# A change to a kernel

A Trainium2 kernel in raw Bass. Each change is traced through the code before it is run; then its result is given, and at the end why.

## The inputs

From the reference program:

~~~python
D_MODEL = 1024
BATCH = 1
SEQ = 512
DEPTH = 1
HEAD_DIM = 64
ATT_WIDTH = D_MODEL // 2
RWKV_WIDTH = D_MODEL - ATT_WIDTH
ATT_HEADS = ATT_WIDTH // HEAD_DIM
RWKV_HEADS = RWKV_WIDTH // HEAD_DIM
MIX_WIDTH = ATT_WIDTH + RWKV_WIDTH
DILATED_PATTERNS = ((128, 1), (512, 4), (2048, 16))
DECAY_LORA = 64
AAA_LORA = 64
GATE_LORA = 128
SHIFT_WIDTH = 3 * RWKV_WIDTH + DECAY_LORA + AAA_LORA + GATE_LORA
IN_WIDTH = 3 * ATT_WIDTH + SHIFT_WIDTH
PEER_N_KEYS = 128
PEER_N_EXPERTS = PEER_N_KEYS * PEER_N_KEYS
PEER_HEADS = 8
PEER_KEY_DIM = 256
PEER_TOPK = 16
PEER_TOKEN_BLOCK = 128
NORM_EPS = 1e-6
LNX_EPS = 64e-5
MASK_VALUE = -1e30
RET_W = 3 * D_MODEL // 8
RET_HEADS = RET_W // HEAD_DIM
HGRN_W = 3 * D_MODEL // 8
HGRN_HEADS = HGRN_W // HEAD_DIM
HGRN_DK = HEAD_DIM
GLA_W = D_MODEL // 4
GLA_HEADS = GLA_W // HEAD_DIM
GLA_DK = HEAD_DIM // 2
GLA_QK = GLA_HEADS * GLA_DK
GLA_GATE_RANK = 16
GLA_TAU = 16.0
D_MIX = RET_W + HGRN_W + GLA_W
CHUNK = 64
ROPE_BASE = 10000.0
def setup_inputs(seed=0):
    out = dict(first_inputs(seed))
    for name, value in second_inputs(seed + 1).items():
        if name != "x":
            out[name + "_2"] = value
    return out
def setup_inputs(seed=0):
    import zlib
    import numpy as np
    out = dict(_drawn_inputs(seed))
    spreads = {}
    factors = {'norm1_g': 4.017,
     'q_norm_g': 8.0,
     'k_norm_g': 8.0,
     'w_decay_up': 6.894,
     'k_k': 3.93,
     'k_a': 3.237,
     'lnx_g': 8.0,
     'lnx_b': 8.0,
     'norm2_g': 8.0,
     'peer_w_query': 3.061,
     'peer_sub_keys1': 3.006,
     'peer_sub_keys2': 3.229,
     'peer_u': 3.38,
     'peer_v': 3.004,
     'norm_mix_2': 5.812,
     'norm_ffn_2': 6.405,
     'ret_norm_2': 8.0,
     'hgrn_norm_2': 8.0,
     'gla_ba_2': 8.0,
     'gla_norm_2': 8.0,
     'router_group_b_2': 8.0,
     'router_expert_b_2': 34.868,
     'norm_final_2': 8.861}
    for name, (base, spread) in spreads.items():
        noise = np.random.default_rng([zlib.crc32(name.encode()), seed]).standard_normal(out[name].shape)
        drawn = base * np.exp(spread * noise) if base else spread * noise
        out[name] = jnp.asarray(drawn.astype(out[name].dtype))
    for name, factor in factors.items():
        out[name] = (out[name] * factor).astype(out[name].dtype)
    return out
~~~

## The kernel

This version passes the check below. Parts that the changes do not touch are left out, as marked.

~~~python
from contextlib import ExitStack
import math
import numpy as np
import concourse.bass as bass
from concourse import mybir
ALU = mybir.AluOpType
ACT = mybir.ActivationFunctionType
AX = mybir.AxisListType
F32 = mybir.dt.float32
F32R = mybir.dt.float32r
I32 = mybir.dt.int32
U32 = mybir.dt.uint32
P = 128
S = 512
TT = S // P
D = 1024
KD = D // P
HD = 64
NEG_LOG_DECAY = math.exp(-0.5)
N_KEYS, PEER_HEADS, TOPK = 128, 8, 16
HK = PEER_HEADS * TOPK
N_EXPERTS, N_GROUPS, PER_GROUP, D_EXPERT = 32, 4, 8, 256
NR = N_GROUPS + N_EXPERTS
MOE_T = 64
MOE_EXTRA = 16
MOE_PAIRS = (N_EXPERTS + MOE_EXTRA) // 2
MOE_PLAIN = N_EXPERTS - MOE_EXTRA
# ... lines 28 to 45 left out
RC = 64
# ... lines 47 to 55 left out
    half = {m: ((r // (2 * m) == c // (2 * m)) & (r % (2 * m) < m) & (c % (2 * m) >= m)) for m in LEVELS}
# ... lines 57 to 73 left out
    bias = np.stack([logs - slope * masked for slope in slopes])
# ... lines 75 to 94 left out
    own = np.where(e < MOE_PLAIN, e, 2 * e - MOE_PLAIN) * MOE_T
    answer = 2 * (np.arange(TT)[None, :, None] * P + r[:, :, None]) + np.arange(2)[None, None, :] - NO_ROW
    row = lambda a: np.broadcast_to(a, (P, len(a)))
# ... lines 98 to 105 left out
        self.bank = [ctx.enter_context(nc.psum_tensor(f"bank{i}", [P, S], F32)) for i in range(8)]
# ... lines 107 to 110 left out
    def sems(self, ctx, *names):
        held = ExitStack()
        found = []
        for name in names:
            n = self.names[name] = self.names.get(name, 0) + 1
            found.append(held.enter_context(self.nc.semaphore(name if n == 1 else f"{name}_{n}")))
        ctx.callback(self.retire, found, held)
        return found if len(found) > 1 else found[0]
# ... lines 119 to 135 left out
        at = VEC_AT[name][0]
# ... lines 137 to 152 left out
        self.core, self.items, self.issued = core, items, 0
# ... lines 154 to 157 left out
    def view(self, i):
        n = self.items[i].shape[1]
        return self.slots[:, i % RING, 0:KD * n].rearrange("p (k n) -> p k n", k=KD)
# ... lines 161 to 169 left out
    def arrived(self, pe, i):
        pe.wait_ge(self.loaded[i % RING], 16 * (i // RING + 1))
def repeat(ap, n):
    return ap.unsqueeze(2).to_broadcast([ap.shape[0], ap.shape[1], n])
def tiled(ap, n):
    return ap.unsqueeze(1).to_broadcast([ap.shape[0], n, ap.shape[1]])
def allocate(core):
    nc = core.nc
    core.x = core.sb("x", [P, KD, S])
    core.vec = core.sb("vec", [P, NVEC])
    core.ident = core.sb("ident", [P, P])
    core.ones = core.sb("ones", [P, P])
    core.headones = core.sb("headones", [P, P])
    core.mod = core.sb("mod", [P, 12 * KD])
    core.gain = core.sb("gain", [P, 4 * KD])
    core.root = core.sb("root", [P, S])
    core.h_rows = nc.dram_tensor("h_rows_kept", (S, D), F32, kind="Internal").ap()
    core.x_kept = nc.dram_tensor("x_kept", (P, KD * S), F32, kind="Internal").ap()
    core.cond_kept = nc.dram_tensor("cond_kept", (1, D), F32, kind="Internal").ap()
    core.answered = nc.dram_tensor("answered", (2 * S, D), F32, kind="Internal").ap()
def tiles_of(core, first, plan):
    found = []
    for i, (kind, evac) in enumerate(plan):
# ... lines 193 to 201 left out
        self.core, self.at, self.conds = core, {}, [None, core.sb("cond_2", [P, D], ctx=st)[:, :]]
        self.dotted, self.added = core.sems(st, "mod_dotted", "mod_added")
# ... lines 204 to 210 left out
        to, loaded, _, other = self.at[n]
# ... lines 212 to 223 left out
        rows, loaded, count, _ = self.at[n]
        if f == 0:
            dve.wait_ge(loaded, count)
        row = rows[:, f * D:f * D + D]
# ... lines 228 to 230 left out
        core = self.core
        dve.wait_ge(self.dotted, hi)
        at = VEC_AT["ada_b"][0]
# ... lines 234 to 242 left out
class LaterModulation:
    FIRST, LAST, PLACES = 64, 96, 3
    AT = [14 + 13 * j // 8 for j in range(32)]
    def __init__(self, core, st):
        self.core, self.made = core, 0
        flat_x = core.x[:, :, :].rearrange("p k t -> p (k t)")
        self.x, self.rows, self.cond = flat_x, [flat_x[:, i * D:i * D + D] for i in range(self.PLACES)], flat_x[:, self.PLACES * D:(self.PLACES + 1) * D]
        self.kept, self.back, self.cond_loaded, self.dotted, self.added = core.sems(st, "x_kept", "x_back", "cond_loaded", "later_dotted", "later_added")
# ... lines 251 to 282 left out
        row = self.rows[j % self.PLACES]
# ... lines 284 to 287 left out
        core, lo, hi = self.core, self.FIRST, self.LAST
        at = VEC_AT["ada_b"][0]
# ... lines 290 to 294 left out
def stage_first(core, zr, qk, v, h, m, bias, bias_loaded):
    nc, ring, x, bank = core.nc, core.ring, core.x, core.bank
    PLAN = [("qk", 0, 4), ("qk", 4, 4), ("z", 12, 2), ("z", 0, 4), ("z", 4, 4), ("z", 8, 4), ("v", 0, 4)]
# ... lines 298 to 310 left out
    gain, shift, rms = core.gain[:, 0:8], core.mod[:, 0:8], core.root
# ... lines 312 to 314 left out
        own = core.sb("mod_rows", [P, 2, 2 * D], ctx=st)
# ... lines 316 to 325 left out
        in_loaded, c_loaded, c2_loaded, c_squashed, squared, summed, logged, inverted, scaled, shifted = core.sems(
            st, "in_loaded", "c_loaded", "c2_loaded", "c_squashed", "squared", "norm_summed", "logged", "inverted", "norm_scaled", "shifted")
        x_loaded, w_first = core.sems(st, "x_loaded0", "x_loaded1"), core.sems(st, "w_first0", "w_first1")
        r_upper, r_split, w_upper, w_split, chunk_used, bank_full = core.sems(
            st, "r_upper", "r_split", "w_upper", "w_split", "chunk_used", "bank_full")
# ... lines 331 to 563 left out
def stage_project(core, first, plan, rhs, only_dve=False, norm=None, root=None, router=None, ahead=None, later=None, rest=None):
    nc, ring = core.nc, core.ring
# ... lines 566 to 568 left out
    ROWS = 3
# ... lines 570 to 575 left out
        r_upper, r_split, w_upper, w_split, chunk_used, act_emptied, dve_emptied = core.sems(
            st, "r_upper", "r_split", "w_upper", "w_split", "chunk_used", "act_emptied", "dve_emptied")
        low_summed, high_summed = core.sems(st, "low_rows_summed", "high_rows_summed")
        bank_full, scaled, shifted, squared, summed, logged = core.sems(st, "bank_full", "norm_scaled", "shifted", "squared", "norm_summed", "logged")
# ... lines 580 to 753 left out
    def evac(eng, psum, f):
        d = dest(f)
        if eng.engine == mybir.EngineType.Activation:
            return eng.activation(d, psum, ACT.Copy)
        return eng.tensor_copy(d, psum)
# ... lines 759 to 764 left out
def stage_attention(core, qk, v, att, m, bias, bias_loaded):
    nc, bank = core.nc, core.bank
# ... lines 767 to 769 left out
    N, PAIR = len(UNITS), 2 * TT
# ... lines 771 to 776 left out
        scored, biased, topped, raised, turned, copied, mixed, inverse, scaled, out_turned, stored, cond_kept = core.sems(
            st, "scored", "biased", "topped", "raised", "turned", "copied", "att_mixed", "inverse", "scaled", "out_turned", "stored", "cond_kept")
# ... lines 779 to 899 left out
    for name, src in (("w_in", "w_in"), ("w_in2", "w_in_2"), ("w_out", "w_out"),
                      ("w_out2", "w_out_2"), ("w_query", "peer_w_query"), ("g_up", "g_up"), ("wa2", "gla_wa2_2")):
# ... lines 902 to 917 left out
        core = Core(nc, dram, ctx)
# ... lines 919 to 925 left out
        core.ring = WeightRing(core, [in1[i] for i in IN1_ORDER] + cuts(dram["w_out"], [512] * 2)
                               + cuts(dram["w_query"], [512] * 4) + [in2[i] for i in IN2_ORDER] + [None]
                               + cuts(dram["w_out2"], [512] * 2))
# ... lines 929 to 933 left out
def first_block(core, first, mixed):
    with ExitStack() as held:
        m = Modulation(core, held)
        with ExitStack() as st:
            zr = core.sb("zr", [P, 14, S], ctx=st)
            with ExitStack() as s2:
                qk = core.sb("qk", [P, KD, S], ctx=s2)
                v = core.sb("v", [P, TT, S], ctx=s2)
                bias, bias_loaded = attention_bias(core, s2)
# ... lines 943 to 947 left out
def stage_rwkv(core, zr, mixed, m):
    nc = core.nc
    R, K, V = 0, 4, 8
# ... lines 951 to 957 left out
def stage_rwkv_scan(core, zr, sig, a, kk, sel, restart, mixed, m):
    nc, bank = core.nc, core.bank
    R, K, V = 0, 4, 8
    ROUNDS, NC, NL = 8, S // RC, len(RLEVELS)
# ... lines 962 to 966 left out
    with ExitStack() as st:
# ... lines 968 to 973 left out
        work = core.sb("rwkv_work", [P, 21, S], ctx=st)
        lent = core.ring.slots[:, :, :].rearrange("p r (j t) -> p (r j) t", t=S)
        own = [work[:, i, :] for i in range(21)]
# ... lines 977 to 981 left out
        ahat, y0, u_sb, states, gain = own[14:19]
# ... lines 983 to 997 left out
        unit_bank = lambda u: bank[4 + u % 4]
# ... lines 999 to 1015 left out
        units = lambda ap: ap.rearrange("p (u t) -> p u t", t=RC)
# ... lines 1017 to 1041 left out
        with nc.Block() as block:
# ... lines 1043 to 1065 left out
            def _(dve):
# ... lines 1067 to 1111 left out
                def level(n, l, h):
# ... lines 1113 to 1118 left out
                    ps = compact(z_bank[h][:, 0:2 * RC], m).rearrange("p (i b) w -> p i b w", i=TT)
# ... lines 1120 to 1305 left out
            def _(act):
# ... lines 1307 to 1336 left out
                def raise_unit(u):
                    act.wait_ge(unit_full, u + 1)
                    act.activation(rates_of_unit(u), unit_bank(u)[:, :], ACT.Tanh, scale=0.5,
                                   bias=half_bias[:, u % 2, 4 * (u // 2 % 2) + u // 4:4 * (u // 2 % 2) + u // 4 + 1]).then_inc(unit_raised, 1)
# ... lines 1341 to 1414 left out
            def _(pe):
                def turn(n, j):
                    f = pair_of(n)
                    src = (zr[:, V + f, :], alpha, beta, kappa)[j]
# ... lines 1419 to 1584 left out
                def sum_squares(f, ps):
                    pe.wait_ge(squared, f + 1)
                    pe.matmul(ps[:, :], core.headones[:, :], rstd[f], start=True, stop=True).then_inc(sq_summed, 1)
                def side(i):
# ... lines 1589 to 1601 left out
                    ps = side_bank((what, f))
                    if what == "sum":
                        sum_squares(f, ps)
                    elif what == "bonus":
                        pe.wait_ge(weighed, f + 1)
                        pe.matmul(ps[:, :], core.headones[:, :], bonus[f], start=True, stop=True).then_inc(b_summed, 1)
                    else:
# ... lines 1609 to 1611 left out
                        pe.matmul(ps[:, :], g_up[:, f * P:f * P + P], gate_in, start=True, stop=True).then_inc(g_full, 1)
# ... lines 1613 to 1625 left out
def stage_residual(core, first, src, gate, router=None, later=None):
    x = core.x
    def evac(half):
        def f(eng, psum, t):
            k = 4 * half + t
# ... lines 1631 to 1637 stand in the diff
    def __init__(self, core, st, sc, idx, gates, scratch, iota):
        self.sc, self.idx, self.gates, self.iota = sc, idx, gates, iota
# ... lines 1640 to 1646 stand in the diff
        small = lambda i: scratch[:, 3, 2 * TOPK * i:2 * TOPK * (i + 1)].rearrange("p (a k) -> p a k", a=2)
        self.val, self.atf, self.partf, self.key = [small(i) for i in range(4)]
        self.best, self.expert, self.near = [scratch[:, 3, i * TOPK:(i + 1) * TOPK] for i in (8, 9, 10)]
        self.at = core.sb("topk_at", [P, 2, TOPK], U32, ctx=st)
        self.pos = core.sb("topk_pos", [P, TOPK], U32, ctx=st)
        self.part = core.sb("topk_part", [P, 2, TOPK], U32, ctx=st)
        self.den = core.sb("gate_den", [P, 1], ctx=st)
    def part_of_head(self, dve, g, part):
        t, h = divmod(g, PEER_HEADS)
        mine = slice(h * TOPK, h * TOPK + TOPK)
        def do(ins):
            self.steps += 1
            ins.then_inc(self.step, 1)
        def settled():
            dve.wait_ge(self.step, self.steps)
        def gated():
            settled()
            dve.sem_inc(self.gate, 1)
        def first_max(values, v):
            gated()
            for r in range(len(v)):
                do(dve.max(v[r][:, 0:8], values[r]))
        def without(values, v, others):
            gated()
            for r in range(len(v)):
                do(dve.match_replace(others[r], v[r][:, 0:8], values[r], self.LOWEST))
        def first_places(values, v, where):
            gated()
            for r in range(len(v)):
                do(dve.max_index(where[r][:, 0:8], v[r][:, 0:8], values[r]))
        def second_max(others, v):
            gated()
            for r in range(len(v)):
                do(dve.max(v[r][:, 8:16], others[r]))
        def second_places(others, v, where):
            gated()
# ... lines 1683 to 1700 stand in the diff
            second_places(two(self.rest), two(self.val), two(self.at))
        elif part == 6:
            settled()
            do(dve.tensor_tensor(self.cand.rearrange("p (a b) -> p a b", a=TOPK), self.val[:, 0, :].unsqueeze(2).to_broadcast(square),
                                 self.val[:, 1, :].unsqueeze(1).to_broadcast(square), ALU.add))
            do(dve.tensor_copy(self.atf, self.at[:, :, :]))
# ... lines 1707 to 1735 left out
        elif part == 15:
# ... lines 1737 to 1740 left out
            settled()
            dve.tensor_copy(self.idx[:, t, mine], self.expert).then_inc(self.head_ready, 1)
            dve.tensor_scalar(self.gates[:, t, mine], self.near, self.den[:, :], None, ALU.mult).then_inc(self.head_ready, 1)
    def raised(self, act, g):
        act.wait_ge(self.near_ready, g + 1)
        act.activation(self.near, self.near, ACT.Exp).then_inc(self.near_raised, 1)
# ... lines 1747 to 1753 stand in the diff
        units += [q3(tile), s3(tile - 1)]
    units += [s3(2 * PEER_HEADS - 1)] + [("turn", 1, g) for g in range(2)]
    return units, early
def stage_peer(core, first, mixed):
    nc, bank, x, ring = core.nc, core.bank, core.x, core.ring
    h2 = mixed
    DEPTH, AHEAD = 8, 2
    OWN, LENT = 7, 2
    SWITCH = 17 * OWN
    HEADS = TT * PEER_HEADS
    N = TT * HK
    ROWS_AT = (84, 94)
    gate2 = core.mod[:, 40:48]
    gain, shift = core.gain[:, 8:16], core.mod[:, 24:32]
    units, EARLY = query_units()
    at_unit = {unit: u for u, unit in enumerate(units)}
    NB, PARTS = 6, 8
    unit_bank = lambda u: bank[2 + u % NB]
# ... lines 1772 to 1776 left out
    scored = lambda g: at_unit[("s0", g // 2, 0)] if g < PEER_HEADS else at_unit[("s3", 2 * (g % PEER_HEADS) + 1, 0)]
# ... lines 1778 to 1781 left out
    with ExitStack() as st:
        idx = core.sb("expert_idx", [P, TT, HK], U32, ctx=st)
        gates = core.sb("expert_gate", [P, TT, HK], ctx=st)
        keys = core.sb("peer_keys", [P, 2 * N_KEYS], ctx=st)
        iota = core.sb("iota16", [P, TOPK], ctx=st)
        scratch = core.sb("topk_scratch", [P, 4, S], ctx=st)
        own = core.sb("expert_rows", [P, OWN, 2 * D], ctx=st)
        hN = core.sb("h_rows", [P, 2, D], ctx=st)
        sc = core.sb("peer_scores", [P, TT, 2 * PEER_HEADS, N_KEYS], ctx=st)
        qa = core.sb("first_queries", [P, 2, 4, P], ctx=st)
        qb = core.sb("later_queries", [P, 2, S - P], ctx=st)
        dot, act_out, weight = [core.sb(name, [P, DEPTH], ctx=st) for name in ("expert_dot", "expert_act", "expert_weight")]
        diag = core.sb("diagonals", [P, DEPTH, P], ctx=st)
        lent = ring.slots[:, (first + 2) % RING, :].rearrange("p (j d) -> p j d", j=LENT)
# ... lines 1796 to 1801 stand in the diff
         act_emptied, squared, summed, rooted, gelu_loaded, row_turned, row_copied) = core.sems(st, *names)
        topk = TopKeys(core, st, sc, idx, gates, scratch, iota)
        squares = lambda t: hN[:, t % 2, :].rearrange("p (k c) -> p k c", k=KD)
        total = bank[6]
        stretches = (slice(0, P), slice(P, S))
        def dest(u):
# ... lines 1808 to 1813 stand in the diff
                return sc[:, 0, :, :].rearrange("p (a h) n -> p a h n", a=2)[:, :, 2 * i:2 * i + 2, :]
            if kind == "q3":
                return qb[:, i % 2, :]
            return sc[:, 1:TT, i % 2 * PEER_HEADS + i // 2, :]
# ... lines 1818 to 1823 stand in the diff
                return ps[:, 0:S - P]
# ... lines 1825 to 1830 stand in the diff
                core.clear_used(sp)
                sp.dma_start(keys[:, :], core.dram["keys"]).then_inc(keys_loaded, 16)
                sp.dma_start(iota[:, :], core.dram["iota16"]).then_inc(iota_loaded, 16)
                ring.load(sp, first + 5)
                sp.wait_ge(keys_loaded, 16)
# ... lines 1836 to 1843 stand in the diff
                        pool.wait_ge(slot_free, earlier[n] + 1)
                    elif j >= OWN:
                        pool.wait_ge(ring.used, first + 3)
                    pool.sem_inc(pool_gate, 1)
                    pool.indirect_dma_start(rows[j], None, core.dram["uv"],
                                            bass.IndirectOffsetOnAxis(idx[:, t, column:column + 1], 0)).then_inc(arrived[j], 16)
                pool.wait_ge(pool_gate, N)
            @block.vector
            def _(dve):
                def invert_block(t):
                    dve.wait_ge(rooted, t + 1)
                    dve.reciprocal(core.root[:, t * P:t * P + P], core.root[:, t * P:t * P + P])
                def add_block(t):
                    for k in range(KD):
                        if k % 4 == 0:
                            dve.wait_ge(y_turned, 2 * t + k // 4 + 1)
# ... lines 1860 to 1874 stand in the diff
                        dve.wait_ge(act_emptied, at_unit[("turn", 1, 1)] + 1)
                    if column == 0 and t >= 2:
                        dve.wait_ge(row_copied, 2 * (t - 1))
                    dve.wait_ge(arrived[slot_of(n)], landed[n])
# ... lines 1879 to 1884 left out
                    if g < HEADS:
                        if n % TOPK == 0:
                            dve.wait_ge(act_emptied, scored(g) + 1)
# ... lines 1888 to 1895 left out
            def _(act):
# ... lines 1897 to 1902 left out
                def root_block(t):
                    act.wait_ge(summed, t + 1)
                    act.activation(core.root[:, t * P:t * P + P], total[:, t * P:t * P + P], ACT.Sqrt, scale=1.0 / D, bias=1e-6).then_inc(rooted, 1)
                def square_block(t):
                    act.wait_ge(dotted, HK * (t + 1))
                    for half in range(2):
                        act.wait_ge(x_added, KD * t + 4 * half + 4)
                        ks = slice(4 * half, 4 * half + 4)
                        act.activation(squares(t)[:, ks, :], x[:, ks, t * P:t * P + P], ACT.Square).then_inc(squared, 1)
                def copy_rows(t, g):
                    act.wait_ge(row_turned, 2 * (t - 2) + g + 1)
                    act.activation(hN[:, t % 2, g * S:g * S + S], bank[7][:, :], ACT.Copy).then_inc(row_copied, 1)
                def copy_unit(u):
# ... lines 1916 to 1929 stand in the diff
                    copy_unit(u)
                act.wait_ge(gelu_loaded, 1)
                for n in range(N):
                    (t, column), j = divmod(n, HK), n % DEPTH
                    if n % TOPK == 0:
                        act.wait_ge(topk.head_ready, 2 * (n // TOPK) + 2)
# ... lines 1936 to 1942 left out
                    act.activation(weight[:, j:j + 1], act_out[:, j:j + 1], ACT.Identity, scale=gates[:, t, column:column + 1]).then_inc(weighed, 1)
# ... lines 1944 to 1946 left out
                    act.activation(diag[:, j, :], core.ident[:, :], ACT.Identity, scale=weight[:, j:j + 1]).then_inc(diagonal, 1)
# ... lines 1948 to 1965 left out
            def _(pe):
# ... lines 1967 to 1980 left out
                def sum_block(t):
                    for k in range(KD):
                        pe.wait_ge(squared, 2 * t + k // 4 + 1)
                        mm = pe.matmul(total[:, t * P:t * P + P], core.ones[:, :], squares(t)[:, k, :], start=k == 0, stop=k == KD - 1)
                    mm.then_inc(summed, 1)
                def first_query(u, part):
                    i = units[u][1]
                    w = ring.view(first + i)
                    if part == 0:
# ... lines 1990 to 1998 stand in the diff
                    w = ring.view(first + tile // 4)
                    pe.wait_ge(shifted, KD + k + 1)
                    f = tile % 4
                    return pe.matmul(unit_bank(u)[:, 0:S - P], w[:, k, f * P:f * P + P], h2[:, k, P:S], start=k == 0, stop=k == KD - 1)
                def first_scores(u):
                    i = units[u][1]
                    pe.wait_ge(keys_loaded, 16)
                    pe.wait_ge(act_emptied, at_unit[("q0", i, 0)] + 1)
# ... lines 2007 to 2012 left out
                def later_scores(u):
                    tile = units[u][1]
                    half = tile % 2
                    pe.wait_ge(act_emptied, at_unit[("q3", tile, 0)] + 1)
# ... lines 2017 to 2020 left out
                def turn(u):
                    _, i, g = units[u]
                    pe.wait_ge(shifted, KD * (2 if i else 1))
                    for j in range(4):
                        mm = pe.transpose(unit_bank(u)[:, j * P:j * P + P], h2[:, 4 * g + j, i * P:i * P + P], core.ident[:, :])
                    return mm
                def step(u, part):
# ... lines 2028 to 2034 stand in the diff
                    elif kind == "s0":
                        mm = first_scores(u)
                    elif kind == "s3":
                        mm = later_scores(u)
                    else:
                        mm = turn(u)
                    if part == PARTS - 1 or kind not in ("q0", "q3"):
                        mm.then_inc(bank_full, 1)
# ... lines 2043 to 2048 stand in the diff
                        pe.wait_ge(act_emptied, len(units))
                    if column == 0 and t >= 2:
                        pe.wait_ge(y_copied, 2 * t - 2)
                    pe.wait_ge(diagonal, n + 1)
                    for half in range(2):
                        mm = pe.matmul(bank[2 * (t % 2) + half][:, :], diag[:, j, :], rows[slot_of(n)][:, D + half * S:D + half * S + S],
# ... lines 2055 to 2066 left out
def second_block(core, first, mixed, out):
    nc = core.nc
    with ExitStack() as st:
# ... lines 2070 to 2077 left out
        rest = LaterModulation(core, st)
        ahead = MixerAhead(core, st, zt, zg, mixed)
        stage_project(core, first, plan, mixed, norm=(core.gain[:, 16:24], core.mod[:, 48:56]), ahead=ahead, rest=rest)
        stage_mixer(core, zt, zg, v, mixed, core.ring.slots[:, (first + len(plan) - 1) % RING, :], ahead, first + len(plan), gate_tiles, rest)
    with ExitStack() as st:
        router = Router(core)
# ... lines 2084 to 2086 left out
        router.experts_semaphores()
        stage_experts(core, router, out, mixed)
class MixerAhead:
# ... lines 2090 to 2100 left out
    def __init__(self, core, st, zt, zg, mixed):
        self.core, self.zt, self.zg = core, zt, zg
# ... lines 2103 to 2109 left out
        self.keys = zg[:, 3:6, :]
        (self.angles_loaded, self.wa_loaded, self.rot_loaded, self.restart_loaded, self.step_sem, self.lb_shift, self.lb_raised, self.sig_done, self.floored,
         self.u_full, self.u_biased, self.u_abs, self.u_logged, self.q_raised, self.reduced, self.turned_angle, self.logged, self.low_logged,
         self.sine_done, self.cosine_done, self.rot_full, self.rot_added) = core.sems(
# ... lines 2114 to 2129 left out
    def on_scalar(self, act, c, emptied_by):
        core, zg, keys, logs, low, u = self.core, self.zg, self.keys, self.logs, self.low, self.u
        if c == 9:
            act.wait_ge(self.lb_shift, 1)
            act.activation(self.lb[:, 2, :], self.lb[:, 2, :], ACT.Exp).then_inc(self.lb_raised, 1)
        if 13 <= c < 16:
            if c == 13:
                emptied_by(act, self.KEYS)
            act.activation(logs[:, c - 13, :], keys[:, c - 13, :], ACT.Sigmoid).then_inc(self.sig_done, 1)
        if 16 <= c < 19:
            act.wait_ge(self.sig_done, c - 15)
            act.activation(keys[:, c - 16, :], keys[:, c - 16, :], ACT.Sigmoid, scale=-1.0).then_inc(self.sig_done, 1)
        if c == 27:
            act.wait_ge(self.u_full, 1)
            act.activation(u[:, 0, :], core.bank[self.U_BANK][:, :], ACT.Identity, bias=core.col("gla_ba_2")).then_inc(self.u_biased, 1)
# ... lines 2145 to 2153 left out
        if c == 35:
            act.wait_ge(self.u_abs, 1)
            act.activation(u[:, 1, :], u[:, 1, :], ACT.Exp, scale=-1.0).then_inc(self.u_logged, 1)
        if c == 37:
            act.wait_ge(self.u_logged, 1)
            act.activation(u[:, 1, :], u[:, 1, :], ACT.Ln, bias=1.0).then_inc(self.u_logged, 1)
        if 38 <= c < 41:
            act.wait_ge(self.floored, 3)
            act.activation(logs[:, c - 38, :], logs[:, c - 38, :], ACT.Ln).then_inc(self.logged, 1)
        if 41 <= c < 44:
            act.activation(low[:, c - 41, :], low[:, c - 41, :], ACT.Ln).then_inc(self.low_logged, 1)
    def on_vector(self, dve, c, r_split, emptied_by):
        core, zg, zt, keys, logs, low, u, lb = self.core, self.zg, self.zt, self.keys, self.logs, self.low, self.u, self.lb
# ... lines 2167 to 2248 left out
        bank = self.core.bank
# ... lines 2250 to 2265 left out
def stage_mixer(core, zt, zg, v, mixed, lent, ahead, first, gate_tiles, rest):
    nc, bank = core.nc, core.bank
    NC, NL = S // RC, len(MIX_LEVELS)
    GATED, GLA, RET, UNITS = 3, 3, 4, 7
    ring = core.ring
# ... lines 2271 to 2277 left out
    with ExitStack() as st:
# ... lines 2279 to 2287 left out
        part = place[19:21]
        by_column = lambda ap: ap.rearrange("p (d c) -> p d c", c=NC)
        total = [by_column(ap) for ap in part]
        keys = zg[:, 3:6, :]
        sq = [zg[:, 0, :], zg[:, 1, :], zg[:, 2, :], zg[:, 9, :], zg[:, 10, :], zg[:, 3, :], zg[:, 4, :], zg[:, 5, :]]
        ROWS = [3, 4, 5, 6, 7, 0, 1, 2]
# ... lines 2294 to 2315 left out
        units = lambda ap: ap.rearrange("p (u t) -> p u t", t=RC)
# ... lines 2317 to 2323 left out
        with nc.Block() as block:
            @block.sync
            def _(sp):
                core.clear_used(sp)
                def heads_of_v(first, last, sem):
                    for h in range(2):
                        for p in range(2):
                            src = v[half_rows(p), :, :].rearrange("p i (f h d) -> p i f h d", h=2, d=HD)[:, :, first:last, h, :]
# ... lines 2332 to 2349 left out
            def _(act):
# ... lines 2351 to 2363 left out
                def copy_keys(g):
                    for n in pairs(g):
                        width = NC * (32 if g == GLA else HD)
                        act.wait_ge(ke_turned, rows_to(g) + n + 1)
                        ps = turn_bank(g, n)
# ... lines 2369 to 2439 left out
            def _(dve):
# ... lines 2441 to 2491 left out
                def merge(g, j):
                    for n in pairs(g):
# ... lines 2494 to 2502 left out
                        else:
                            m = MIX_LEVELS[j - 1]
                            ps = bank[no % 4][:, 0:S // 2].rearrange("p (u b w) -> p u b w", u=NC, w=m)
# ... lines 2506 to 2522 left out
                def gate(j):
                    row = mixed[:, ROWS[j], :]
# ... lines 2525 to 2527 left out
                def scale(j):
                    row = mixed[:, ROWS[j], :]
# ... lines 2530 to 2714 left out
class Router:
    def __init__(self, core):
        self.core = core
        new = lambda name: core.ctx.enter_context(core.nc.semaphore(name))
        (self.loaded, self.zeroed, self.weighed, self.row_summed, self.square_summed, self.scored, self.scored_copied) = [
            new(name) for name in ("router_loaded", "router_zeroed", "router_weighed", "row_summed", "square_summed", "logits_scored", "scored_copied")]
        self.w_arrived = [new(f"expert_arrived{s}") for s in range(MOE_SLOTS)]
    def experts_semaphores(self):
        core = self.core
# ... lines 2724 to 2741 left out
        core = self.core
        self.gain, self.shift = gain, shift
# ... lines 2744 to 2746 left out
        self.shifted = core.sb("router_shifted", [P, KD, NR], ctx=st)
# ... lines 2748 to 2753 left out
        self.table = core.sb("dispatch", [P, N_EXPERTS + MOE_EXTRA + P + MOE_PAIRS + 2 * TT + 1], ctx=st)
# ... lines 2755 to 2759 left out
        _, u, e = unit_of(m)
# ... lines 2761 to 2797 left out
    def score(self, pe, squares, x_ready, last):
        x, weighted, ones = self.core.x, self.weighted, self.sum_column
# ... lines 2800 to 2825 left out
    rest = iter(range(3, plain))
# ... lines 2827 to 2832 left out
    n, part = divmod(m, 2 * MOE_UNITS)
    u, half = divmod(part, 2)
# ... lines 2835 to 2839 left out
    nc, bank, T, N = core.nc, core.bank, MOE_T, MOE_PAIRS
    r = router
    iota, earlier, table = r.iota, r.earlier, r.table
# ... lines 2843 to 2850 left out
        n, part = divmod(m, 2 * MOE_UNITS)
# ... lines 2852 to 2861 left out
        root = core.sb("token_root", [P, TT], ctx=st)
        lg = core.sb("logits", [P, TT, NR], ctx=st)
        bias = core.sb("logit_bias", [P, NR], ctx=st)
# ... lines 2865 to 2871 left out
        at = core.sb("expert_at", [P, TT, 8], U32, ctx=st)
# ... lines 2873 to 3298 left out
~~~

## The check

Each version is built for the chip and then run in the instruction-level simulator with its race detector on. The run must end, and the outputs must be finite and agree with the reference within bounds. A version can fail by a data race, a semaphore race, a deadlock, NaN or inf, wrong values, a read of memory that it has not written, or a refusal by the build. The simulator fills memory that was never written with NaN and refuses most reads of bytes that still belong to an earlier tile.

## Change 1, to the kernel above

~~~diff
--- before.py
+++ after.py
@@ -1631,7 +1631,7 @@
             return eng.scalar_tensor_tensor(out=x[:, k, :], in0=psum, scalar=gate[:, k:k + 1], in1=x[:, k, :],
                                             op0=ALU.mult, op1=ALU.add)
         return f
-    stage_project(core, first, [("T", [evac(0)] * 4), ("T", [evac(1)] * 4)], src, only_dve=True, root=core.root if router is None else None, router=router, later=later)
+    stage_project(core, first, [("T", [evac(0)] * 4), ("T", [evac(1)] * 4)], src, only_dve=True, router=router, later=later)
 class TopKeys:
     LOWEST = -3.0e38
     PARTS = 16
@@ -1640,7 +1640,6 @@
         self.step, self.gate, self.near_ready, self.near_raised, self.head_ready = core.sems(
             st, "topk_step", "topk_gate", "near_ready", "near_raised", "head_ready")
         self.steps = 0
-        self.row = scratch[:, 0, 0:2 * N_KEYS].rearrange("p (a n) -> p a n", a=2)
         self.rest = scratch[:, 0, 2 * N_KEYS:4 * N_KEYS].rearrange("p (a n) -> p a n", a=2)
         self.cand, self.cand_rest = scratch[:, 1, 0:TOPK * TOPK], scratch[:, 1, TOPK * TOPK:2 * TOPK * TOPK]
         self.pick = scratch[:, 2, :].rearrange("p (k a) -> p k a", a=TOPK)
@@ -1683,18 +1682,15 @@
             for r in range(len(v)):
                 do(dve.max_index(where[r][:, 8:16], v[r][:, 8:16], others[r]))
         two = lambda ap: [ap[:, 0, :], ap[:, 1, :]]
+        row = [self.sc[:, t, h, :], self.sc[:, t, PEER_HEADS + h, :]]
         square = [P, TOPK, TOPK]
         p4 = self.pick.rearrange("p (a k) b -> p a k b", a=2)
-        if part == 0:
-            settled()
-            sc = self.sc[:, t, :, :].rearrange("p (a h) n -> p a h n", a=2)[:, :, h, :]
-            do(dve.tensor_copy(self.row, sc))
-        elif part == 1:
-            first_max(two(self.row), two(self.val))
+        if part == 1:
+            first_max(row, two(self.val))
         elif part == 2:
-            without(two(self.row), two(self.val), two(self.rest))
+            without(row, two(self.val), two(self.rest))
         elif part == 3:
-            first_places(two(self.row), two(self.val), two(self.at))
+            first_places(row, two(self.val), two(self.at))
         elif part == 4:
             second_max(two(self.rest), two(self.val))
         elif part == 5:
@@ -1747,7 +1743,8 @@
 def query_units():
     q0, s0 = lambda i: ("q0", i, 0), lambda i: ("s0", i, 0)
     q3, s3 = lambda tile: ("q3", tile, 0), lambda tile: ("s3", tile, 0)
-    units = [q0(0), ("turn", 0, 0), ("turn", 0, 1), s0(0), q0(1), s0(1), q3(0), q3(1), s3(0), q3(2), s3(1)]
+    units = [(kind, h, 0) for h in range(2) for kind in ("raw", "offset", "raw_scores")]
+    units += [("turn", 0, 0), ("turn", 0, 1), q0(1), s0(1), q3(0), q3(1), s3(0), q3(2), s3(1)]
     early = len(units)
     units += [q0(2), q3(3), s0(2), s3(2), q3(4), s3(3), q3(5), s3(4), q3(6), s3(5), q3(7), s3(6), q0(3), s3(7), q3(8), s0(3)]
     for tile in range(9, 2 * PEER_HEADS):
@@ -1796,6 +1793,16 @@
         rows = [own[:, j, :] for j in range(OWN)] + [lent[:, j, :] for j in range(LENT)]
         arrived = [core.ctx.enter_context(nc.semaphore(f"rows_arrived{j}")) for j in range(OWN + LENT)]
         y = qa[:, :, :, :].rearrange("p i f t -> p (i f t)")
+        work = own[:, OWN - 1, :]
+        gx = work[:, 0:KD * (P + 1)].rearrange("p (k t) -> p k t", t=P + 1)
+        raw = [work[:, 1032 + 258 * h:1032 + 258 * (h + 1)].rearrange("p (f t) -> p f t", t=P + 1) for h in range(2)]
+        offset = qb[:, :, 0:2 * N_KEYS]
+        added, root_column, table = work[:, 1548:1548 + P], work[:, 1676:1677], work[:, 1677:1680]
+        first_squares = diag[:, :, :]
+        later_squares = own[:, OWN - 3:OWN - 1, :].rearrange("p a d -> p (a d)")[:, 0:KD * (S - P)].rearrange("p (k t) -> p k t", t=S - P)
+        gained, shift_placed, first_squared, later_squared, first_added, first_summed, later_summed, first_ranged, first_rooted, later_rooted = core.sems(
+            st, "gained", "shift_placed", "first_squared", "later_squared", "first_added", "first_summed", "later_summed", "first_ranged", "first_rooted", "later_rooted")
+        root_spread, head_scored, head_scaled = core.sems(st, "root_spread", "head_scored", "head_scaled")
         names = ["keys_loaded", "iota_loaded", "pool_gate", "scaled", "shifted", "slot_free", "dotted", "gelued", "weighed", "diagonal", "y_copied",
                  "y_turned", "x_added", "bank_full", "act_emptied", "squared", "norm_summed", "rooted", "gelu_loaded", "row_turned", "row_copied"]
         (keys_loaded, iota_loaded, pool_gate, scaled, shifted, slot_free, dotted, gelued, weighed, diagonal, y_copied, y_turned, x_added, bank_full,
@@ -1808,6 +1815,10 @@
             kind, i, g = units[u]
             if kind == "turn":
                 return hN[:, i % 2, g * S:g * S + S]
+            if kind == "raw":
+                return raw[i]
+            if kind == "offset":
+                return offset[:, i, :]
             if kind == "q0":
                 return qa[:, i % 2, :, :].rearrange("p f t -> p (f t)")
             if kind == "s0":
@@ -1818,6 +1829,12 @@
         def shaped(u):
             kind = units[u][0]
             ps = unit_bank(u)
+            if kind == "raw":
+                return ps[:, 0:2 * (P + 1)].rearrange("p (f t) -> p f t", t=P + 1)
+            if kind == "offset":
+                return ps[:, 0:2 * N_KEYS]
+            if kind == "raw_scores":
+                return ps[:, 0:2 * N_KEYS].rearrange("p (a n) -> p a n", a=2)
             if kind == "s0":
                 return ps[:, :].rearrange("p (a h n) -> p a h n", a=2, h=2)
             if kind == "q3":
@@ -1825,6 +1842,8 @@
             if kind == "s3":
                 return ps[:, 0:S - P].rearrange("p (t n) -> p t n", t=TT - 1)
             return ps[:, :]
+        head_scores = lambda h: sc[:, 0, :, :].rearrange("p (a h) n -> p a h n", a=2)[:, :, h, :]
+        head_offset = lambda h: offset[:, h, :].rearrange("p (a n) -> p a n", a=2)
         with nc.Block() as block:
             @block.sync
             def _(sp):
@@ -1836,8 +1855,20 @@
                 sp.wait_ge(iota_loaded, 16)
             @block.gpsimd
             def _(pool):
+                pool.tensor_copy(gx[:, :, P:P + 1], shift.unsqueeze(2)).then_inc(shift_placed, 1)
+                pool.wait_ge(first_rooted, 2)
+                for half in range(2):
+                    ks = slice(4 * half, 4 * half + 4)
+                    pool.tensor_tensor(h2[:, ks, 0:P], x[:, ks, 0:P], tiled(core.root[:, 0:P], 4), ALU.mult).then_inc(root_spread, 1)
+                pool.wait_ge(head_scaled, 1)
+                pool.tensor_tensor(head_scores(1), head_scores(1), head_offset(1), ALU.add).then_inc(head_scored, 1)
                 for n in range(N):
                     (t, column), j = divmod(n, HK), slot_of(n)
+                    if n == OWN - 3:
+                        pool.wait_ge(later_summed, 1)
+                    if n == OWN - 1:
+                        pool.wait_ge(act_emptied, at_unit[("raw_scores", 1, 0)] + 1)
+                        pool.wait_ge(later_rooted, 2)
                     if n % TOPK == 0:
                         pool.wait_ge(topk.head_ready, 2 * (n // TOPK) + 2)
                     if earlier[n] is not None:
@@ -1860,15 +1891,30 @@
                         xk = x[:, k, t * P:t * P + P]
                         dve.scalar_tensor_tensor(out=xk, in0=bank[4 + k // 4][:, (k % 4) * P:(k % 4) * P + P],
                                                  scalar=gate2[:, k:k + 1], in1=xk, op0=ALU.mult, op1=ALU.add).then_inc(x_added, 1)
-                for ts in stretches:
-                    for k in range(KD):
-                        dve.scalar_tensor_tensor(out=h2[:, k, ts], in0=x[:, k, ts], scalar=gain[:, k:k + 1], in1=core.root[:, ts],
-                                                 op0=ALU.mult, op1=ALU.mult).then_inc(scaled, 1)
+                for k in range(KD):
+                    dve.tensor_scalar(gx[:, k, 0:P], x[:, k, 0:P], gain[:, k:k + 1], None, ALU.mult).then_inc(gained, 1)
+                dve.wait_ge(first_squared, 1)
+                dve.tensor_reduce(added, first_squares.rearrange("p k t -> p t k"), AX.X, ALU.add).then_inc(first_added, 1)
+                dve.wait_ge(first_ranged, 2)
+                dve.reciprocal(root_column, root_column).then_inc(first_rooted, 1)
+                dve.reciprocal(core.root[:, 0:P], core.root[:, 0:P]).then_inc(first_rooted, 1)
                 dve.wait_ge(iota_loaded, 16)
-                for g in range(AHEAD):
-                    dve.wait_ge(act_emptied, scored(g) + 1)
-                    for part in range(topk.PARTS):
-                        topk.part_of_head(dve, g, part)
+                dve.wait_ge(first_rooted, 1)
+                u = at_unit[("raw_scores", 0, 0)]
+                dve.wait_ge(act_emptied, at_unit[("offset", 0, 0)] + 1)
+                dve.wait_ge(bank_full, u + 1)
+                dve.scalar_tensor_tensor(out=head_scores(0), in0=shaped(u), scalar=root_column, in1=head_offset(0),
+                                         op0=ALU.mult, op1=ALU.add).then_inc(head_scored, 1)
+                dve.wait_ge(head_scored, 1)
+                for part in range(topk.PARTS):
+                    topk.part_of_head(dve, 0, part)
+                dve.wait_ge(later_rooted, 2)
+                for k in range(KD):
+                    dve.scalar_tensor_tensor(out=h2[:, k, P:S], in0=x[:, k, P:S], scalar=gain[:, k:k + 1], in1=core.root[:, P:S],
+                                             op0=ALU.mult, op1=ALU.mult).then_inc(scaled, 1)
+                dve.wait_ge(head_scored, 2)
+                for part in range(topk.PARTS):
+                    topk.part_of_head(dve, 1, part)
                 for n in range(N):
                     (t, column), j = divmod(n, HK), n % DEPTH
                     if column == 0 and t == 1:
@@ -1916,14 +1962,46 @@
                     act.wait_ge(bank_full, u + 1)
                     if u in last_of_item:
                         act.sem_inc(ring.used, 1)
+                    if units[u] == ("raw_scores", 0, 0):
+                        act.wait_ge(head_scored, 1)
+                        act.sem_inc(act_emptied, 1)
+                        return
+                    if units[u] == ("raw_scores", 1, 0):
+                        act.wait_ge(first_rooted, 1)
+                        act.activation(head_scores(1), shaped(u), ACT.Identity, scale=root_column).then_inc(head_scaled, 1)
+                        act.wait_ge(head_scaled, 1)
+                        act.sem_inc(act_emptied, 1)
+                        return
                     act.activation(dest(u), shaped(u), ACT.Copy).then_inc(act_emptied, 1)
-                for i, ts in enumerate(stretches):
-                    for k in range(KD):
-                        act.wait_ge(scaled, i * KD + k + 1)
-                        act.activation(h2[:, k, ts], h2[:, k, ts], ACT.Identity, bias=shift[:, k:k + 1]).then_inc(shifted, 1)
+                def square_later(half):
+                    ks = slice(4 * half, 4 * half + 4)
+                    act.activation(later_squares[:, ks, :], x[:, ks, P:S], ACT.Square, scale=D ** -0.5).then_inc(later_squared, 1)
+                act.activation(first_squares, x[:, :, 0:P], ACT.Square, scale=D ** -0.5).then_inc(first_squared, 1)
+                act.activation(table[:, 0:1], core.ones[:, 0:1], ACT.Sqrt)
+                square_later(0)
                 for u in range(EARLY):
+                    if u == at_unit[("offset", 0, 0)]:
+                        act.wait_ge(first_summed, 1)
+                        act.activation(root_column, bank[1][:, 0:1], ACT.Sqrt, bias=1e-6).then_inc(first_ranged, 1)
+                        act.activation(core.root[:, 0:P], bank[1][:, P:2 * P], ACT.Sqrt, bias=1e-6).then_inc(first_ranged, 1)
+                    if u == at_unit[("raw", 1, 0)]:
+                        square_later(1)
+                        for k in range(KD):
+                            act.wait_ge(root_spread, k // 4 + 1)
+                            act.activation(h2[:, k, 0:P], h2[:, k, 0:P], ACT.Identity, scale=gain[:, k:k + 1], bias=shift[:, k:k + 1]).then_inc(shifted, 1)
+                    if u == at_unit[("q0", 1, 0)]:
+                        act.activation(table[:, 1:2], core.ones[:, 0:1], ACT.Exp)
+                        topk.raised(act, 0)
+                        act.activation(table[:, 2:3], core.ones[:, 0:1], ACT.Ln)
+                        act.wait_ge(later_summed, 1)
+                        act.activation(core.root[:, P:S], bank[0][:, 0:S - P], ACT.Ln, bias=1e-6).then_inc(later_rooted, 1)
+                        act.wait_ge(later_rooted, 1)
+                        act.activation(core.root[:, P:S], core.root[:, P:S], ACT.Exp, scale=-0.5).then_inc(later_rooted, 1)
                     if u == at_unit[("q3", 0, 0)]:
-                        topk.raised(act, 0)
+                        act.wait_ge(head_scored, 2)
+                        for k in range(KD):
+                            act.wait_ge(scaled, k + 1)
+                            act.activation(h2[:, k, P:S], h2[:, k, P:S], ACT.Identity, bias=shift[:, k:k + 1]).then_inc(shifted, 1)
                     if u == at_unit[("s3", 0, 0)]:
                         topk.raised(act, 1)
                         act.activation(act_out[:, 0:1], core.ones[:, 0:1], ACT.Gelu).then_inc(gelu_loaded, 1)
@@ -1990,9 +2068,37 @@
                         ring.arrived(pe, first + i)
                     f = part // 2
                     for k in range(part % 2 * 4, part % 2 * 4 + 4):
-                        if u == 0 and part < 2:
-                            pe.wait_ge(shifted, k + 1)
+                        pe.wait_ge(shifted, KD)
                         mm = pe.matmul(unit_bank(u)[:, f * P:f * P + P], w[:, k, f * P:f * P + P], h2[:, k, 0:P], start=k == 0, stop=k == KD - 1)
+                    return mm
+                def raw_query(u):
+                    h = units[u][1]
+                    w = ring.view(first)
+                    if h == 0:
+                        ring.arrived(pe, first)
+                        pe.wait_ge(shift_placed, 1)
+                    for f in range(2):
+                        at = (2 * h + f) * P
+                        for k in range(KD):
+                            pe.wait_ge(gained, k + 1)
+                            mm = pe.matmul(unit_bank(u)[:, f * (P + 1):(f + 1) * (P + 1)], w[:, k, at:at + P], gx[:, k, :], start=k == 0, stop=k == KD - 1)
+                    return mm
+                def sum_first():
+                    pe.wait_ge(first_added, 1)
+                    pe.matmul(bank[1][:, 0:1], added, core.ones[:, 0:1], start=True, stop=True)
+                    pe.matmul(bank[1][:, P:2 * P], core.ones[:, :], added, start=True, stop=True).then_inc(first_summed, 1)
+                def sum_later():
+                    for k in range(KD):
+                        pe.wait_ge(later_squared, k // 4 + 1)
+                        mm = pe.matmul(bank[0][:, 0:S - P], core.ones[:, :], later_squares[:, k, :], start=k == 0, stop=k == KD - 1)
+                    mm.then_inc(later_summed, 1)
+                def raw_scores(u):
+                    kind, h, _ = units[u]
+                    pe.wait_ge(keys_loaded, 16)
+                    pe.wait_ge(act_emptied, at_unit[("raw", h, 0)] + 1)
+                    for half in range(2):
+                        q = raw[h][:, half, 0:P] if kind == "raw_scores" else raw[h][:, half, P:P + 1].to_broadcast([P, P])
+                        mm = pe.matmul(unit_bank(u)[:, half * N_KEYS:half * N_KEYS + N_KEYS], q, keys[:, half * N_KEYS:half * N_KEYS + N_KEYS], start=True, stop=True)
                     return mm
                 def later_query(u, k):
                     tile = units[u][1]
@@ -2028,7 +2134,11 @@
                     kind = units[u][0]
                     if part == 0 and u >= NB:
                         pe.wait_ge(act_emptied, u - NB + 1)
-                    if kind == "q0":
+                    if kind == "raw":
+                        mm = raw_query(u)
+                    elif kind in ("offset", "raw_scores"):
+                        mm = raw_scores(u)
+                    elif kind == "q0":
                         mm = first_query(u, part)
                     elif kind == "q3":
                         mm = later_query(u, part)
@@ -2043,6 +2153,10 @@
                 for u in range(EARLY):
                     for part in range(PARTS if units[u][0] in ("q0", "q3") else 1):
                         step(u, part)
+                    if units[u] == ("raw", 0, 0):
+                        sum_first()
+                    if units[u] == ("turn", 0, 1):
+                        sum_later()
                 for n in range(N):
                     (t, column), j = divmod(n, HK), n % DEPTH
                     if column == 0 and t == 1:
~~~

### Trace

1. The hunks in order.
 - `stage_residual`: `root=` dropped from `stage_project`.
 - `TopKeys`: `self.row` and part 0 go; parts 1 to 3 read `sc` directly.
 - `query_units`: `q0(0)`, `s0(0)` become raw, offset and raw_scores for heads 0 and 1.
 - `stage_peer` views: `gx`, `raw`, `added`, `root_column`, `table` in `own` slot 6; `later_squares` in slots 4 and 5; `first_squares` in `diag`; `offset` in `qb`; 13 semaphores.
 - `dest` and `shaped` gain new kinds; `head_scores` and `head_offset` are added.
 - Pool: shift column, x times root into h2, head 1 addition, waits at n = 4 and n = 6.
 - DVE: `gx`, reduction, reciprocals, head 0, later h2, head 1.
 - ACT: squares, roots, shifts, special unit branches.
 - PE: `raw_query`, `sum_first` (bank 1), `sum_later` (bank 0), `raw_scores`.

2. Extents. A row of `own` has 2048 floats. `gx` takes 8*129 = 1032; `raw` takes 1032..1290 and 1290..1548; `added` 1548..1676; `root_column` 1676; `table` 1677..1680. No overlap. `later_squares` takes 8*384 = 3072 of 4096. `first_squares` is [P,8,128], equal to `diag`. `offset` takes 256 of 384 columns. In PSUM, raw uses 258 columns and `sum_later` 384, both under 512. No SBUF is added.

3. Unit numbers: raw0=0, offset0=1, raw_scores0=2, raw1=3, offset1=4, raw_scores1=5, turns 6 and 7, q0(1)=8, s0(1)=9, q3(0)=10, q3(1)=11, s3(0)=12, q3(2)=13, s3(1)=14; EARLY=15. Does anything still ask for `("s0",0,0)`? `scored(g)` with g of 0 or 1 would, but its DVE prologue use is replaced. The n loop must start at g = AHEAD = 2, giving s0(1), since the prologue does heads 0 and 1. The definition of `last_of_item` is left out.

4. Arithmetic. `raw` is W^T(gain*x), and column 128 is W^T shift. Head h takes weight columns `(2*h+f)*P`, tiles 2h and 2h+1, as item 0 held for q0(0). The score is raw.key * root per token plus shift.key. `matmul(bank[1][:, 0:1], added, ones)` puts the token sum on partitions, right for a partition scalar; the second product replicates it for `core.root`. Squares carry D**-0.5, so the sum is the mean. The second `start=True` in bank 1 clears bits, not data (the Trainium skill's "PSUM — Partial Sum Buffer"), so column 0 survives. The same holds for the two raw groups, run one after the other.

5. First cross-engine trips. Pool places shift and increments `shift_placed`; DVE makes eight `gained`; PE runs raw0, then waits `first_added`. ACT has produced `first_squared` first, so DVE reduces. PE sums; ACT, before copying unit 1, takes both square roots (`first_ranged` 2); DVE inverts both (`first_rooted` 2). PE offset0 waits `act_emptied` 1, given by the raw0 copy, before the unit 1 block. No cycle.

6. Head 0: DVE waits `act_emptied` 2 and `bank_full` 3, then reads bank 4. ACT waits `head_scored` 1 before its `sem_inc(act_emptied)`. Could that sequencer increment overtake ACT's copy of offset0? No: `head_scored` 1 required `act_emptied` 2. PE unit 8, the next user of bank 4, waits 3. For head 1, `wait_ge(head_scaled, 1)` precedes the increment, so unit 11 cannot enter bank 7 early.

7. Can Pool's `head_scored` meet a wait meant for DVE's? Pool needs `head_scaled`, which ACT gives only after `head_scored` 1. The values are ordered.

8. Later part. ACT at unit 3 squares the second half, then waits `root_spread` 1 and 2, from Pool after `first_rooted` 2. It applies gain and shift: `shifted` 8. PE turns need 8. PE then runs `sum_later` with `later_squared` 2. ACT at unit 8 waits `near_ready` 1, which DVE gives during head 0 without needing the later root. Then Ln, wait, Exp give `later_rooted` 2. DVE proceeds, produces `scaled` 8, waits `head_scored` 2 and runs head 1. ACT at unit 10 waits `head_scored` 2 and each `scaled`; at unit 12 `raised(act, 1)` meets DVE's head 1. PE unit 9 needs only unit 8's copy. No circular wait.

9. `qb`: q3(0) and q3(1) overwrite the offsets. Both reads are finished at `head_scored` 2, awaited by ACT before unit 10. Closed.

10. hN: earlier, s0(0) followed the turns, so its wait covered hN rows for the n = 0 dot. What covers them now? DVE waits `later_rooted` 2, whose increments sit at unit 8, behind ACT's copies of units 6 and 7. The ScalarE queue is strict FIFO by the Trainium skill's PSUM page, and copies of one engine precede the later increment. The cover remains through another semaphore.

11. Gathers into borrowed slots. n = 4 (slot 4) waits `later_summed` 1, and n = 5 follows on the queue. n = 6 waits `act_emptied` 6 and `later_rooted` 2. The first covers PE reads of `gx` and `raw`, DVE's read of `root_column` through `head_scored`, and ACT's own read; the second covers the `table` writes of Exp and Ln. Slots 0 to 3 are not borrowed. `diag` is overwritten by ACT long after `first_summed`, hence after the reduction read it. Banks 0 and 1 are taken by y only after `diagonal` 1, which ACT produces after both reads.

12. `core.root`: DVE inverts columns 0:128 after `first_ranged` 2, Pool reads after `first_rooted` 2, ACT writes 128:512 separately, DVE reads those after `later_rooted` 2. DVE's scalar operand `root_column` is protected by `dve.wait_ge(first_rooted, 1)`.

13. TopK. Part 1 keeps `settled()` through `gated()`. It writes `val` at scratch 3 columns 0:32, while the previous head's untracked part 15 reads `expert`, `near` and `den`, elsewhere. `sc[:, t, h]` and `sc[:, t, 8+h]` are the same rows the copy took. Head 0 waits `head_scored` 1, head 1 waits 2, later heads wait `act_emptied`. Part 0 matches no branch and issues nothing.

14. Operands. Pool touches only SBUF. DVE's head 0 has one PSUM input and one SBUF input. The zero-step stationary operand is an ordinary access pattern on `raw`, written before by ACT. Biases are 1e-6, already used with Sqrt. Whether 13 more semaphores fit cannot be counted from the printed lines. The router residual already passes `root=None`; the combination with no router rests in left-out lines.

15. Numerics: Sqrt with reciprocal and the reordered score change rounding only; near ties in top-16 could move, but fp32 is kept throughout. The riskiest new access is the DVE read of hN at n = 0, closed by `dve.wait_ge(later_rooted, 2)` behind the turn copies. No fault follows from the printed lines, so the forecast is a pass, with remaining risk in unseen definitions and selection rounding.

Verdict before the run: it passes the check (chance of passing: 80 in 100).

### Result

The version passed the check. It also gave the right result on a Trainium2 chip.

## Why change 1 passed

A near version failed with a data race:

~~~text
RaceCondition: Single-core race (core 0)
WRITE(later_queries) without proper synchronization with prior op READ(later_queries) which is Pool instruction #54, but this WRITE is only synchronized with Pool instructions through #53.
Prior Instruction I-9028 :  PL TensorTensor wait:S[head_scaled]>=1 out=[dt.float32@peer_scores_set+128:[[8192, 128], [1024, 2], [1, 128]]] in=[dt.float32@peer_scores_set+128:[[8192, 128], [1024, 2], [1, 128]], dt.float32@later_queries_set+384:[[768, 128], [1, 256]]] op=AluOpType.add  update:S[head_scored]++1
[cut]
~~~

From that version to this one:

~~~diff
--- before.py
+++ after.py
@@ -1999,4 +1999,5 @@
                         act.activation(core.root[:, P:S], core.root[:, P:S], ACT.Exp, scale=-0.5).then_inc(later_rooted, 1)
                     if u == at_unit[("q3", 0, 0)]:
+                        act.wait_ge(head_scored, 2)
                         for k in range(KD):
                             act.wait_ge(scaled, k + 1)
~~~

The easiest place to break was `qb`. The change keeps the two head offsets there (`offset = qb[:, :, 0:2 * N_KEYS]`), and `dest` later sends the q3 copies to `qb[:, i % 2, :]`. Pool reads the second offset in `pool.tensor_tensor(head_scores(1), head_scores(1), head_offset(1), ALU.add)`. ACT must not write q3 results before that read has finished. Its other waits at q3(0) are on `scaled`, which DVE gives before its own `dve.wait_ge(head_scored, 2)`, and on `bank_full`, and neither shows Pool's addition complete. `act.wait_ge(head_scored, 2)` closes it: the first increment follows DVE's read of head 0's offset and the second completes Pool's addition, and both q3 copies come later on ACT's queue.

The near version lacks only that line. Its message names Pool's TensorTensor, waiting `head_scaled`, with an input at `later_queries_set+384` on a row of 768: that is `offset[:, 1, :]`. The write is likely ACT's copy of q3(1) into `qb[:, 1, :]`, since the message does not print it. It had seen Pool only through #53. The rule is in the code and the message: within a Block, a write to a buffer that another engine reads needs a wait that cannot pass before the last reader has completed.

The trace in hindsight. Step 9 decided it: it named the offsets in `qb`, the q3 copies over them, and ACT's wait for `head_scored` 2, the same line the near run lacks. Recounted: 13 new semaphores, EARLY 15, unit 2 and unit 8 both on bank 4, unit 5 and unit 11 both on bank 7. Step 15 ranked the hN read as riskiest; the near run shows `qb` one line away from a race. Step 3 assumed that the main loop takes up at head 2, and steps 3 and 14 left `last_of_item`, the semaphore total and the residual without a root open. The pass and the chip run settle these for this kernel, as well as the top-16 rounding doubt in step 15.

To carry over. To carry over: when a change parks temporary data in a buffer that later copies overwrite within a Block, find the last reader on every engine and check that the overwriting engine waits, directly or through a chain of waits, on an increment made by that read or by a later compute instruction or explicit drain of its engine (for a read of its own, an explicit drain serves too); a wait on work that neither depends on that read nor follows it on its engine does not cover it.
